# A change to a kernel

A Trainium2 kernel in Tile for eight cores. Each change is traced through the code before it is run; then its result is given, and at the end why.

## The inputs

From the reference program:

~~~python
D_MODEL = 2048
BATCH = 1
SEQ = 256
DEPTH = 1
CONV_WIDTH = D_MODEL // 2
DW_CONV_SIZE = 31
SG_WIDTH = D_MODEL // 2
SG_CHUNK = 128
SG_GROUPS = 8
SG_GROUP_DIM = SG_WIDTH // SG_GROUPS
N_HEADS = D_MODEL // 128
N_KV_GROUPS = 4
HEADS_PER_GROUP = N_HEADS // N_KV_GROUPS
HEAD_DIM = D_MODEL // 32
CMP_BLOCK = 32
CMP_STRIDE = 16
CMP_HIDDEN = 4 * HEAD_DIM
SLC_BLOCK = 64
SLC_TOP_N = 16
WINDOW = 512
NSA_Q_BLOCK = 64
D_FF = 5632
FFN_CONV_SIZE = 3
A_IN = 2 * CONV_WIDTH
B_IN = 2 * SG_WIDTH
Q_IN = N_HEADS * HEAD_DIM
KV_IN = 6 * N_KV_GROUPS * HEAD_DIM
NSA_GATE_IN = 3 * N_HEADS
MERGE_IN = 3 * D_MODEL
N_IN = A_IN + B_IN + Q_IN + KV_IN + NSA_GATE_IN + MERGE_IN
EPS = 1e-6
NEG = -1e30
FORCE = 1e4
kernel_name = "hybrid_conformer_gmlp_nsa_block"
~~~

The reference program's inputs, by name, type and shape, before any split over the cores:

~~~text
x: bfloat16 [1, 256, 2048]
norm_mix_pre: bfloat16 [1, 2048]
norm_mix_post: bfloat16 [1, 2048]
norm_ffn_pre: bfloat16 [1, 2048]
norm_ffn_post: bfloat16 [1, 2048]
w_in: bfloat16 [1, 2048, 12848]
conv_a_w: bfloat16 [1, 31, 1024]
conv_a_b: bfloat16 [1, 1024]
ln_a_g: bfloat16 [1, 1024]
ln_a_b: bfloat16 [1, 1024]
w_a_out: bfloat16 [1, 1024, 2048]
ln_b_g: bfloat16 [1, 1024]
ln_b_b: bfloat16 [1, 1024]
sg_w: bfloat16 [1, 8, 128, 128]
sg_b: bfloat16 [1, 8, 128]
w_b_out: bfloat16 [1, 1024, 2048]
cmp_pe_k: bfloat16 [1, 32, 64]
cmp_w1_k: bfloat16 [1, 32, 64, 256]
cmp_w2_k: bfloat16 [1, 256, 64]
cmp_pe_v: bfloat16 [1, 32, 64]
cmp_w1_v: bfloat16 [1, 32, 64, 256]
cmp_w2_v: bfloat16 [1, 256, 64]
w_c_out: bfloat16 [1, 1024, 2048]
w_o: bfloat16 [1, 2048, 2048]
w_up: bfloat16 [1, 2048, 11264]
ffn_conv_w: bfloat16 [1, 3, 11264]
ffn_conv_b: bfloat16 [1, 11264]
w_down: bfloat16 [1, 5632, 2048]
~~~

## The kernel

This version passes the check below. Parts that the changes do not touch are left out, as marked.

~~~python
import concourse.bass as bass
import concourse.tile as tile
from concourse import mybir
BF = mybir.dt.bfloat16
F32 = mybir.dt.float32
I32 = mybir.dt.int32
ACTF = mybir.ActivationFunctionType
ALU = mybir.AluOpType
AX = mybir.AxisListType
ET = mybir.EngineType
GR = [list(range(8))]
C8 = ("core_a", "core_b", "hbm")
EPS = 1e-6
def input_shard_spec():
    return {
        "w_a_out": (None, None, C8),
        "w_b_out": (None, None, C8),
        "w_c_out": (None, None, C8),
        "w_o": (None, C8, None),
        "w_down": (None, None, C8),
        "sg_w": (None, C8, None, None),
        "sg_b": (None, C8, None),
# ... lines 23 to 34 left out
def kernel(tc, ins, outs):
    nc = tc.nc
    out = outs[0]
    V, S, G, T, SY = nc.vector, nc.scalar, nc.gpsimd, nc.tensor, nc.sync
# ... lines 39 to 43 left out
    with tc.sbuf_pool(name="keep", bufs=1) as P, tc.psum_pool(name="ps", bufs=1) as PS:
        def kt(shape, dt, name):
            return P.tile(shape, dt, name=name)
        def b8(name):
            return P.tile([128, 4096], BF, name=name, tag="b8", bufs=5)
        def psA(shape, dt=F32):
            return PS.tile(shape, dt, name="psA", tag="psA", bufs=4)
        def psB(shape, dt=F32):
            return PS.tile(shape, dt, name="psB", tag="psB", bufs=2)
        def psC(shape, dt=F32):
            return PS.tile(shape, dt, name="psC", tag="psC", bufs=2)
# ... lines 55 to 86 left out
        PRM = kt([128, 35], F32, "PRM")
        fw = [kt([4, 704], BF, f"fw{h}") for h in range(2)]
        FPR = kt([128, 11, 4], F32, "FPR")
        xoT = kt([128, 16, 32], F32, "xoT")
        pbc = kt([128, 256], BF, "pbc")
        gt = kt([128, 3, 2, 256], BF, "gt")
        mg = [kt([128, 2, 128], BF, f"mg{i}") for i in range(2)]
        hist = kt([128, 11, 2], F32, "hist")
        corr = kt([128, 11, 2], F32, "corr")
        def preload(f):
            S.activation(dum[:], epsc[:], f)
        def warm(n):
            p = psC([128, 128])
            for _ in range(n):
                T.matmul(p[:], ones[:], ones[:], start=True, stop=True)
        big = []
        DEPTH = 3
        def ld(o, i, throttle=True):
            d = SY.dma_start(out=o, in_=i)
            if throttle:
                if len(big) >= DEPTH:
                    tc.add_manual_dep(d.ins, big[-DEPTH].ins.name, mybir.DependencyInfo(mybir.DependencyClass.Sync, mybir.DependencyReason.DATA))
                big.append(d)
            return d
        def hold(load, after):
            tc.add_manual_dep(load.ins, after.ins.name, mybir.DependencyInfo(mybir.DependencyClass.Sync, mybir.DependencyReason.DATA))
        EA = tc.sbuf_pool(name="early", bufs=1)
        E = EA.__enter__()
        def et(shape, dt, name):
            return E.tile(shape, dt, name=name)
        MS = tc.manual_schedule()
        with MS, tc.collective(replica_groups=GR, shared_outs=[t[:] for t in shared], sems=30) as cc:
            sem_i = [0]
            def bcast(dst, src, pat, acquire, a2a=False, **kx):
                s = cc.sems[sem_i[0]]
                sem_i[0] += 1
                kw = dict(rearrange=pat) if a2a else dict(repeat=pat)
                inc = cc.remote_dma_broadcast_einops(dst, src, remote_sem=s, **kw, **kx)
                cc.wait_inc(s, inc, acquire=[acquire])
            AGP = "R p f -> S p R f"
# ... lines 127 to 141 left out
            for i in range(2):
                ld(xt[i], x[i * 128:(i + 1) * 128, :], False)
            def colload(t, t0, c0, n, parts=2):
                r = 16 // parts
                for h in range(parts):
                    ld(t[:, h * r:(h + 1) * r, t0:t0 + n], w_in[h * r * 128:(h + 1) * r * 128, bass.ds(c0, n)].rearrange("(k p) c -> p k c", p=128))
                    for _ in range(2):
                        if tiny:
                            ld(*tiny.pop(0), False)
            def w4(name):
                return et([128, 16, 128], BF, name)
# ... lines 153 to 164 left out
            def gload(j):
                t = b8(f"wM{j}")[:].rearrange("p (a b) -> p a b", b=256)
                for h in range(2):
                    d = ld(t[:, 8 * h:8 * h + 8], w_in[1024 * h:1024 * h + 1024, bass.ds(pid * 256 + 6704 + 2048 * j, 256)].rearrange("(k p) c -> p k c", p=128))
                    if j == 0 and h == 0:
                        wM_first.append(d)
                wM[j] = t
# ... lines 172 to 198 left out
            NP = 12
            DV = 14
# ... lines 201 to 209 left out
            S.activation(rst[:, 1, 1:2], ss[:, 2:3], ACTF.Sqrt, scale=1.0 / 2048, bias=epsc[:])
            wb = lambda a, n: PW0[:, a:a + n].unsqueeze(2).broadcast_to([128, n, 128])
            def xnorm(i, h):
                V.tensor_scalar(xn[i][:, 1024 * h:1024 * h + 1024], xt[i][:, 1024 * h:1024 * h + 1024], rst[:, i, 2:3], None, ALU.mult)
            def xtr(i, h):
                pts = []
                for u in range(2):
                    pt = psA([128, 4, 128], BF)
                    for k in range(4):
                        q = 8 * h + 4 * u + k
                        T.transpose(pt[:, k, :], xn[i][:, q * 128:(q + 1) * 128], ident[:])
                    pts.append(pt)
                return pts
            def xev(pt, i, q, eng):
                if eng == "v":
                    V.tensor_tensor(xT[:, q:q + 4, 128 * i:128 * i + 128], pt[:], wb(q, 4), ALU.mult)
                else:
                    for k in range(4):
                        S.activation(xT[:, q + k, 128 * i:128 * i + 128], pt[:, k, :], ACTF.Copy, scale=PW0[:, q + k:q + k + 1])
# ... lines 229 to 271 left out
            def mmT(ps, w, n=16):
                for k in range(n):
                    T.matmul(ps, w(k), xT[:, k, :], start=(k == 0), stop=(k == n - 1))
            def gate_mm(j, i, cs=(0, 1), pg=None, ks=(0, 16)):
                pg = pg or psA([128, 2, 128])
                for c in cs:
                    for k in range(*ks):
                        T.matmul(pg[:, c, :], wM[j][:, k, 128 * c:128 * c + 128], xT[:, k, 128 * i:128 * i + 128], start=(k == 0), stop=(k == 15))
                return j, i, cs, pg
            def gate_ev(j, i, cs, pg):
                c0, c1 = cs[0], cs[-1] + 1
                S.activation(gt[:, j, c0:c1, 128 * i:128 * i + 128], pg[:, c0:c1, :], ACTF.Tanh, scale=0.5)
            def gates(j, i, cs=(0, 1)):
                gate_ev(*gate_mm(j, i, cs))
# ... lines 286 to 290 left out
            S.activation(tg[:], pa[1][:], ACTF.Tanh, scale=0.5)
            mmT(pa[0][:], lambda k: wA[:, k, :])
            hA = et([128, 286], BF, "hA")
            V.memset(hA[:, 0:30], 0.0)
            V.scalar_tensor_tensor(hA[:, 30:286], tg[:], 1.0, pa[0][:], ALU.add, ALU.mult)
            cacc = [et([128, 256], F32, f"cacc{q}") for q in range(2)]
            def vtaps(a, b):
                for k in range(a, b):
                    c = cacc[k % 2]
                    if k < 2:
                        V.tensor_scalar(c[:], hA[:, k:k + 256], hpr[:, k:k + 1], None, ALU.mult)
                    else:
                        V.scalar_tensor_tensor(c[:], hA[:, k:k + 256], hpr[:, k:k + 1], c[:], ALU.mult, ALU.add)
            vtaps(0, 5)
            pc = psA([64, 256])
            mmT(pc[:], lambda k: wC[:, k, :])
            sC = et([64, 8, 4, 15], BF, "sC")
            cv = pc[0:64, :].rearrange("p (n q l) -> p q l n", q=4, l=4)
# ... lines 309 to 311 left out
            for i in range(2):
                for t, fill in ((cmb, -1e30), (cm01, 0.0)):
                    if i == 0:
                        G.memset(t[:], 0.0 if fill else 1.0)
                    G.affine_select(out=t[:, 2 * i:2 * i + 2, :], in_=t[:, 2 * i:2 * i + 2, :], pattern=[[0, 2], [-16, 15]], compare_op=ALU.is_ge, fill=fill, base=128 * i - 31, channel_multiplier=1)
            vtaps(5, 9)
            pp = psC([128, 35], BF)
            T.transpose(pp[:], prow[:], ident[0:35, 0:35])
            V.tensor_copy(PRM[:], pp[:])
            pw = lambda a, n=1: PRM[:, a:a + n]
            hgb = et([128, 2], F32, "hgb")
            V.tensor_scalar(hgb[:], pw(33, 2), 0.5, None, ALU.mult)
            png = psC([128, 2, 48])
            for i in range(2):
                for j in range(2):
                    T.matmul(png[:, i, :], xow[:, j, 128 * i:128 * i + 128], wN[:, j, :], start=(j == 0), stop=(j == 1))
            pkv = psA([128, 256])
            mmT(pkv[:], lambda k: wKV[:, k, :])
            kvs = et([128, 256], BF, "kvs")
            S.copy(kvs[:], pkv[:])
# ... lines 332 to 335 left out
            vtaps(9, DV)
            V.scalar_tensor_tensor(cacc[0][:], cacc[0][:], pw(32), cacc[1][:], ALU.add, ALU.add)
            prw = psC([128, 384])
            T.matmul(prw[:], ones[0:1, :], brow[:], start=True, stop=True)
# ... lines 340 to 395 left out
            for q in range(2):
                d = ld(wo[:, :, 1024 * q:1024 * q + 1024], ins["w_o"][0, :, 1024 * q:1024 * q + 1024].rearrange("(k p) c -> p k c", p=128))
                wo_ld = d if q == 0 else wo_ld
            pu = psA([128, 256])
            mmT(pu[:], lambda k: wU[:, k, :])
            gu = et([128, 256], F32, "gu")
            S.activation(gu[:], pu[:], ACTF.Gelu)
            preload(ACTF.Exp)
            R = et([128, 2, 2, 2], F32, "R")
            V.tensor_reduce(R[:].rearrange("p s b i -> p (s b i)"), stg[:].rearrange("p r f -> p f r"), AX.X, ALU.add)
            V.tensor_scalar(R[:], R[:], 1.0 / 1024, None, ALU.mult)
            vA = et([128, 2, 2], F32, "vA")
            V.scalar_tensor_tensor(vA[:], R[:, 0], -1.0, R[:, 0], ALU.mult, ALU.mult)
            V.scalar_tensor_tensor(vA[:], vA[:], EPS, R[:, 1], ALU.add, ALU.add)
            rm = et([128, 2, 2, 2], F32, "rm")
            nh = et([128, 1], F32, "nh")
            V.memset(nh[:], -0.5)
            G.tensor_tensor(rm[:, 0], vA[:], nh[:].unsqueeze(2).broadcast_to([128, 2, 2]), ALU.pow)
            V.scalar_tensor_tensor(rm[:, 1], R[:, 0], -1.0, rm[:, 0], ALU.mult, ALU.mult)
            S.activation(ngt[:], ngt[:], ACTF.Tanh, scale=0.5)
            V.tensor_scalar(ngt[:], ngt[:], 1.0, 0.5, ALU.add, ALU.mult)
            qs = et([128, 256], BF, "qs")
            qx = et([128, 256], BF, "qx")
            pq = psA([128, 256])
            mmT(pq[:], lambda k: wQ[:, k, :])
            S.mul(qs[:], pq[:], 0.125)
            for h in range(2):
                S.copy(qx[64 * h:64 * h + 64, :], qs[64 - 64 * h:128 - 64 * h, :])
            qd = lambda h, b: (qs if h == b else qx)[64 * b:64 * b + 64, :]
            rs = et([128, 2, 4], F32, "rs")
            nm = et([128, 2, 4], F32, "nm")
            cf = et([128, 2, 4], F32, "cf")
            pr = [et([128, 4, 128 * (i + 1)], BF, f"pr{i}") for i in range(2)]
            pT = [et([128, 4, i + 1, 128], BF, f"pT{i}") for i in range(2)]
            def scores(i, b):
                n = 128 * (i + 1)
                sc = psB([128, 2, n])
                T.matmul(sc[:, :, n - 128:n], ident[:], maskb[:].unsqueeze(1).broadcast_to([128, 2, 128]), start=True, stop=False)
                for h in range(2):
                    for z in range(i + 1):
                        T.matmul(sc[:, h, 128 * z:128 * z + 128], qd(h, b)[:, 128 * i:128 * i + 128], kk[64 * b:64 * b + 64, 128 * z:128 * z + 128], start=False, stop=(h == 1 and z == i))
                V.tensor_reduce(nm[:, i, 2 * b:2 * b + 2], sc[:], AX.X, ALU.max, negate=True)
                for h in range(2):
                    u = 2 * b + h
                    S.activation(pr[i][:, u, :], sc[:, h, :], ACTF.Exp, bias=nm[:, i, u:u + 1], accum_out=rs[:, i, u:u + 1])
            def pscale(i):
                V.reciprocal(cf[:, i, :], rs[:, i, :])
                yield
                V.tensor_tensor(cf[:, i, :].rearrange("p (b h) -> p b h", b=2), cf[:, i, :].rearrange("p (b h) -> p b h", b=2), ngt[:, i, :].rearrange("p (h g) -> p g h", h=2)[:, 1:3, :], ALU.mult)
                yield
                for u in range(4):
                    V.tensor_scalar(pr[i][:, u, :], pr[i][:, u, :], cf[:, i, u:u + 1], None, ALU.mult)
                    yield
            def ptrans(i):
                ptp = psC([128, 4, i + 1, 128], BF)
                for u in range(4):
                    for z in range(i + 1):
                        T.transpose(ptp[:, u, z, :], pr[i][:, u, 128 * z:128 * z + 128], ident[:])
                (V.tensor_copy if i == 0 else S.copy)(pT[i][:], ptp[:])
            pvt = psC([128, 2, 128], BF)
            for z in range(2):
                T.transpose(pvt[:, z, :], vT[:, 128 * z:128 * z + 128], ident[:])
            pb = psA([128, 2, 2, 128])
            for s in range(2):
                for i in range(2):
                    T.matmul(pb[:, s, i, :], rm[:, s, 0, i:i + 1].broadcast_to([128, 128]), identf[:], start=True, stop=True)
            vh = et([128, 2, 128], F32, "vh")
            vb = et([128, 2, 128], BF, "vb")
            for i in range(2):
                G.tensor_scalar(vh[:, i, :], gv[:, i, :], rm[:, 0, 1, i:i + 1], rm[:, 1, 1, i:i + 1], ALU.mult, ALU.add)
            G.tensor_tensor(vh[:], vh[:], gbc.unsqueeze(1).broadcast_to([128, 2, 128]), ALU.mult)
            G.tensor_tensor(vb[:], vh[:], bbc.unsqueeze(1).broadcast_to([128, 2, 128]), ALU.add)
            hz = et([128, 4, 15], F32, "hz")
            V.tensor_reduce(hz[:].rearrange("p a n -> p (a n)"), rcH[:].rearrange("p r f -> p f r"), AX.X, ALU.add)
            th = et([128, 4, 15], F32, "th")
            S.activation(th[:], hz[:], ACTF.Tanh, scale=0.5)
            vt = et([128, 2, 128], BF, "vt")
            V.tensor_copy(vt[:], pvt[:])
            yc = et([128, 256], F32, "yc")
            V.tensor_tensor(yc[:], yy[:, 0, :], pb[:, 0].rearrange("p a b -> p (a b)"), ALU.mult)
            V.tensor_scalar(th[:], th[:], 1.0, 0.5, ALU.add, ALU.mult)
            V.tensor_tensor(yc[:], yc[:], pb[:, 1].rearrange("p a b -> p (a b)"), ALU.add)
            hs = et([128, 4, 15], F32, "hs")
            V.tensor_tensor(hs[:], th[:], hz[:], ALU.mult)
            tA = et([128, 256], F32, "tA")
            S.activation(tA[:], yc[:], ACTF.Tanh, scale=hgb[:, 0:1], bias=hgb[:, 1:2])
            ya = et([128, 256], F32, "ya")
            G.tensor_scalar(ya[:], yc[:], hgb[:, 0:1], hgb[:, 1:2], ALU.mult, ALU.add)
            scores(0, 0)
            hh = et([128, 4, 15], BF, "hh")
            V.tensor_copy(hh[:], hs[:])
            hl = et([128, 2, 15], BF, "hl")
            V.tensor_tensor(hl[:], hs[:, 0:2], hh[:, 0:2], ALU.subtract)
            scores(0, 1)
            ptw = psC([128, 128], BF)
            T.transpose(ptw[:], sgw[:], ident[:])
            sgT = et([128, 128], BF, "sgT")
            V.tensor_tensor(sgT[:], ptw[:], mask01[:], ALU.mult)
            g00 = gate_mm(0, 0, (0,))
            pkc = psC([64, 15])
            for t in range(2):
                for z, h_ in enumerate((hh, hl)):
                    T.matmul(pkc[:], w2[:, 0, t, :], h_[:, t, :], start=(t == 0 and z == 0), stop=(t == 1 and z == 1))
            pvc = psC([15, 64])
            for t in range(2):
                T.matmul(pvc[:], hh[:, 2 + t, :], w2[:, 1, t, :], start=(t == 0), stop=(t == 1))
            kcs = et([64, 1], F32, "kcs")
            V.tensor_reduce(kcs[:], pkc[:], AX.X, ALU.add)
            V.tensor_scalar(kcs[:], kcs[:], 1.0 / 15, None, ALU.mult)
            kc = et([64, 15], BF, "kc")
            V.tensor_scalar(kc[:], pkc[:], kcs[:], None, ALU.subtract)
            vc = et([15, 64], BF, "vc")
            S.copy(vc[:], pvc[:])
            gate_mm(0, 0, (1,), g00[3])
            aact = et([128, 256], BF, "aact")
            V.scalar_tensor_tensor(aact[:], tA[:], 1.0, ya[:], ALU.add, ALU.mult)
            bcast(Ag[:], aact[:], AGP, Ag[:])
            scc = psC([128, 2, 2, 15])
            for i in range(2):
                for h in range(2):
                    T.matmul(scc[:, i, h, :], qd(h, 0)[:, 128 * i:128 * i + 128], kc[:], start=True, stop=True)
            gate_ev(0, 0, (0, 1), g00[3])
            s1 = et([128, 4, 15], F32, "s1")
            m1 = et([128, 4], F32, "m1")
            e1 = et([128, 4, 15], F32, "e1")
            pcm = et([128, 4, 15], BF, "pcm")
            p0, p1 = pscale(0), pscale(1)
            nxt = lambda p: next(p, None)
            nxt(p0)
            V.tensor_tensor(s1[:], scc[:].rearrange("p i h n -> p (i h) n"), cmb[:], ALU.add)
            nxt(p0)
            V.tensor_reduce(m1[:], s1[:], AX.X, ALU.max)
            nxt(p0)
            V.tensor_tensor(s1[:], s1[:], m1[:].unsqueeze(2).broadcast_to([128, 4, 15]), ALU.subtract)
            S.activation(e1[:], s1[:], ACTF.Exp)
            for _ in range(4):
                nxt(p0)
            scores(1, 0)
            V.tensor_tensor(e1[:], e1[:], cm01[:], ALU.mult)
            V.tensor_reduce(m1[:], e1[:], AX.X, ALU.add)
            scores(1, 1)
            V.tensor_scalar(m1[:], m1[:], 1e-30, None, ALU.max)
            pf = psA([128, 2, 128])
            for i in range(2):
                T.matmul(pf[:, i, :], vb[:, i, :], sgT[:], start=True, stop=True)
            fs = et([128, 2, 128], F32, "fs")
            bact = et([128, 256], BF, "bact")
            gates(1, 0, (0,))
            V.reciprocal(m1[:], m1[:])
            V.tensor_tensor(m1[:].rearrange("p (i h) -> p i h", i=2), m1[:].rearrange("p (i h) -> p i h", i=2), ngt[:].rearrange("p i (h g) -> p i g h", h=2)[:, :, 0, :], ALU.mult)
            V.tensor_tensor(pcm[:], e1[:], m1[:].unsqueeze(2).broadcast_to([128, 4, 15]), ALU.mult)
            V.tensor_tensor(fs[:], pf[:], sgb.unsqueeze(1).broadcast_to([128, 2, 128]), ALU.add)
            V.tensor_tensor(bact[:], fs[:].rearrange("p a b -> p (a b)"), gu[:], ALU.mult)
            bcast(Bg[:], bact[:], AGP, Bg[:])
            ptrans(0)
            for _ in range(7):
                nxt(p1)
            gates(1, 0, (1,))
            ptc = psC([15, 4, 128], BF)
            for u in range(4):
                T.transpose(ptc[:, u, :], pcm[:, u, :], ident[:])
            pTc = et([15, 4, 128], BF, "pTc")
            V.tensor_copy(pTc[:], ptc[:])
            gates(0, 1, (0,))
            ptrans(1)
            gates(2, 0)
            po = psA([128, 256])
            for i in range(2):
                for h in range(2):
                    o = po[64 * h:64 * h + 64, 128 * i:128 * i + 128]
                    for b in range(2):
                        for z in range(i + 1):
                            T.matmul(o, vt[:, z, 64 * b:64 * b + 64], pT[i][:, 2 * b + h, z, :], start=(b == 0 and z == 0), stop=False)
                    T.matmul(o, vc[:], pTc[:, 2 * i + h, :], start=False, stop=True)
            oT = et([128, 256], BF, "oT")
            o_done = S.copy(oT[:], po[:])
            hold(wo_ld, o_done)
            bcast(Cg[:], oT[:], AGP, Cg[:])
            EA.__exit__(None, None, None)
            LA = tc.sbuf_pool(name="late", bufs=1, reuse_waits="tile")
            L = LA.__enter__()
            def lt(shape, dt, name, **k):
                return L.tile(shape, dt, name=name, **k)
            small = []
            xob = b8("xo")
            xo = xob[0:32, 0:2048]
            for i in range(2):
                small.append((xo[16 * i:16 * i + 16, :], x[bass.ds(pid * 16 + 128 * i, 16), :]))
            for h in range(2):
                small.append((fw[h][0:3, :], ins["ffn_conv_w"][0, :, bass.ds(pid * 704 + 5632 * h, 704)]))
                small.append((fw[h][3:4, :], ins["ffn_conv_b"][:, bass.ds(pid * 704 + 5632 * h, 704)]))
            small.append((pbc[:], ins["norm_ffn_post"][0].partition_broadcast(128)))
            wu = lt([128, 16, 1408], BF, "wu")
            wul = {}
            for tag, c0, o0, n, parts in (("ga", 0, 0, 448, 4), ("va", 5632, 768, 384, 4), ("gb", 448, 448, 256, 2), ("vb", 5632 + 384, 1152, 256, 2), ("vm", 5632 + 640, 704, 64, 1)):
                r = 16 // parts
                for q in range(parts):
                    wul[tag, q] = ld(wu[:, r * q:r * q + r, o0:o0 + n], w_up[128 * r * q:128 * r * (q + 1), bass.ds(pid * 704 + c0, n)].rearrange("(k p) c -> p k c", p=128))
                    if (tag, q) == ("ga", 1):
                        for _ in range(6):
                            ld(*small.pop(0), False)
                    elif tag == "va" and small:
                        ld(*small.pop(0), False)
            hold(wul["ga", 0], o_done)
            GI = {"a": 0, "b": 1, "c": 2}
            G_ = {"a": Ag, "b": Bg, "c": Cg}
            def branch_mm(i, n):
                p = psA([128, 2, 128])
                for c in range(2):
                    for k in range(8):
                        T.matmul(p[:, c, :], wxo[n][:, k, 128 * c:128 * c + 128], G_[n][:, k, 128 * i:128 * i + 128], start=(k == 0), stop=(k == 7))
                return p
            def branch_ev(i, n, p):
                m = lt([128, 2, 128], F32, f"m{n}", tag=f"m{n}", bufs=2)
                V.scalar_tensor_tensor(m[:], gt[:, GI[n], :, 128 * i:128 * i + 128], 1.0, p[:], ALU.add, ALU.mult)
                return m
            def branch_out(i, n):
                return branch_ev(i, n, branch_mm(i, n))
            sndb = b8("snd")
            snd = [sndb[:, 2048 * i:2048 * i + 2048].rearrange("p (s j t) -> p s j t", s=8, t=16) for i in range(2)]
            def wo_ev(i, jq, p):
                dst = snd[i][:, :, 4 * jq:4 * jq + 4, :].rearrange("p s j t -> p j s t")
                src = p[:].rearrange("p j (s t) -> p j s t", s=8)
                if jq % 2 == 0:
                    return S.mul(dst, src, 0.5)
                else:
                    return V.tensor_scalar(dst, src, 0.5, None, ALU.mult)
            def wo_all(i, before):
                pw1 = [psA([128, 4, 128]) for _ in range(4)]
                for c in range(2):
                    before(c)
                    for jq in range(4):
                        for jj in range(4):
                            j = 4 * jq + jj
                            T.matmul(pw1[jq][:, jj, :], wo[:, c, 128 * j:128 * j + 128], mg[i][:, c, :], start=(c == 0 and jj == 0), stop=(c == 1 and jj == 3))
                for jq in range(4):
                    e = wo_ev(i, jq, pw1[jq])
                return e
            def wo_first():
                for jq in range(4):
                    p = psA([128, 4, 128])
                    for jj in range(4):
                        j = 4 * jq + jj
                        for k in range(2):
                            T.matmul(p[:, jj, :], wo[:, k, 128 * j:128 * j + 128], mg[0][:, k, :], start=(k == 0), stop=(k == 1))
                    e = wo_ev(0, jq, p)
                return e
            def wo_send(i):
                bcast(rcv[i][:], snd[i].rearrange("p s j t -> p s (j t)"), A2P, rcv[i][:], a2a=True)
            bc16 = lambda a: a.unsqueeze(2).broadcast_to([128, 16, 16])
            bcj = lambda a: a.unsqueeze(1).broadcast_to([128, 16, 16])
            st = [dict() for _ in range(2)]
            def sum_mm(i):
                st[i]["mx"] = mx = psB([128, 16, 16])
                for r in range(8):
                    T.matmul(mx[:].rearrange("p a b -> p (a b)"), ident[:], rcv[i][:, r, :], start=(r == 0), stop=(r == 7))
            def sum_ev(i):
                d = st[i]
                d["xw"] = xw = lt([128, 16, 16], F32, f"xw{i}")
                V.tensor_tensor(xw[:], d["mx"][:], bc16(pw(0, 16)), ALU.mult)
                d["sq"] = sq = lt([128, 16, 16], BF, f"sq{i}")
                S.activation(sq[:], d["mx"][:], ACTF.Square)
            def norm_sum(i):
                sum_mm(i)
                sum_ev(i)
            def stat_mm(i, n):
                p = psC([128, 16])
                for j in range(16):
                    T.matmul(p[:], ones[:], st[i][n][:, j, :], start=(j == 0), stop=(j == 15))
                st[i]["p" + n] = p
            def rstd(i, n, name):
                r = lt([128, 16], F32, name)
                q = lt([128, 16], F32, name + "q")
                S.activation(r[:], st[i]["p" + n][:], ACTF.Sqrt, scale=1.0 / 2048, bias=epsc[:])
                V.reciprocal(q[:], r[:])
                return q
            def norm_post(i):
                d = st[i]
                r1 = rstd(i, "sq", f"r1{i}")
                d["x1"] = x1 = lt([128, 16, 16], F32, f"x1{i}")
                V.tensor_tensor(x1[:], d["xw"][:], bcj(r1[:]), ALU.mult)
                V.tensor_tensor(x1[:], x1[:], xoT[:, :, 16 * i:16 * i + 16], ALU.add)
                d["sq2"] = sq2 = lt([128, 16, 16], BF, f"sq2{i}")
                S.activation(sq2[:], x1[:], ACTF.Square)
                d["hw"] = hw = lt([128, 16, 16], F32, f"hw{i}")
                (V if i == 0 else G).tensor_tensor(hw[:], x1[:], bc16(pw(16, 16)), ALU.mult)
            def norm_pre(i):
                d = st[i]
                r2 = rstd(i, "sq2", f"r2{i}")
                h2 = lt([128, 16, 16], BF, f"h2{i}")
                e = V.tensor_tensor(h2[:], d["hw"][:], bcj(r2[:]), ALU.mult)
                if i == 0:
                    hold(wul["va", 3], e)
                bcast(Hg[i][:].rearrange("p r j t -> p r (j t)"), h2[:].rearrange("p j t -> p (j t)"), AGP, Hg[i][:])
            def send_x1(i):
                d = st[i]
                x1b = lt([128, 8, 32], BF, f"x1b{i}")
                S.copy(x1b[:], d["x1"][:].rearrange("p (s j) t -> p s (j t)", s=8))
                bcast(X1g[i][:].rearrange("p r j t -> p r (j t)"), x1b[:], A2P, X1g[i][:], a2a=True)
            m = {}
            def half_ba(i):
                m[i] = branch_out(i, "a")
                b = branch_out(i, "b")
                V.tensor_tensor(m[i][:], m[i][:], b[:], ALU.add)
            def half_c(i):
                c = branch_out(i, "c")
                V.tensor_tensor(mg[i][:], c[:], m[i][:], ALU.add)
            half_ba(0)
            gates(0, 1, (1,))
            half_c(0)
            gates(1, 1, (0,))
            hold(wul["ga", 2], wo_first())
            wo_send(0)
            gates(1, 1, (1,))
            gates(2, 1)
            preload(ACTF.Sqrt)
            norm_sum(0)
            pxo = psC([128, 16, 32], BF)
            for k in range(16):
                T.transpose(pxo[:, k, :], xo[:, 128 * k:128 * k + 128], ident[0:32, 0:32])
            V.tensor_copy(xoT[:], pxo[:])
            pfw = psA([128, 11, 4], BF)
            for h in range(2):
                for j in range(5):
                    T.transpose(pfw[:, 5 * h + j, :], fw[h][:, 128 * j:128 * j + 128], ident[0:4, 0:4])
                T.transpose(pfw[64 * h:64 * h + 64, 10, :], fw[h][:, 640:704], ident[0:4, 0:4])
            stat_mm(0, "sq")
            V.tensor_copy(FPR[:], pfw[:])
            a1 = branch_mm(1, "a")
            norm_post(0)
            b1 = branch_mm(1, "b")
            stat_mm(0, "sq2")
            c1 = [psA([128, 128]) for _ in range(2)]
            for c in range(2):
                for k in range(8):
                    T.matmul(c1[c][:], wxo["c"][:, k, 128 * c:128 * c + 128], Cg[:, k, 128:256], start=(k == 0), stop=(k == 7))
            m[1] = branch_ev(1, "a", a1)
            b = branch_ev(1, "b", b1)
            V.tensor_tensor(m[1][:], m[1][:], b[:], ALU.add)
            norm_pre(0)
            mc = lt([128, 2, 128], F32, "mc", tag="mc", bufs=2)
            def merge_c(c):
                V.scalar_tensor_tensor(mc[:, c, :], gt[:, 2, c, 128:256], 1.0, c1[c][:], ALU.add, ALU.mult)
                V.tensor_tensor(mg[1][:, c, :], mc[:, c, :], m[1][:, c, :], ALU.add)
            hold(wul["gb", 1], wo_all(1, merge_c))
            wo_send(1)
            send_x1(0)
            wd = [b8(f"wd{q}")[:].rearrange("p (r j c) -> p r j c", r=8, c=256) for q in range(2)]
            wde = b8("wde")
            wd2 = wde[:, 0:2048].rearrange("p (r c) -> p r c", c=256)
            wdm = wde[:, 2048:3072].rearrange("p (q c) -> p q c", c=256)
            wdn = ins["w_down"][0]
            for q in range(2):
                for r in range(8):
                    ld(wd[q][:, r], wdn[704 * r + 256 * q:704 * r + 256 * q + 256, :].rearrange("(j p) c -> p j c", p=128), r % 4 == 0)
            wv = wdn.rearrange("(r q) c -> q r c", q=704)
            ld(wd2, wv[512:640])
            for r in range(8):
                ld(wdm[16 * r:16 * r + 16], wdn[704 * r + 640:704 * r + 704, :].rearrange("(q p) c -> p q c", p=16), False)
            fsl = lambda h, j, a: FPR[:, 5 * h + j, a:a + 1]
            def up_mm(i, j, gap=None):
                p = [psA([128, 128]) for _ in range(2)]
                for h in range(2):
                    if h and gap:
                        gap()
                    for k in range(16):
                        w = wu[:, k, 768 * h + 128 * j:768 * h + 128 * j + 128]
                        T.matmul(p[h][:], w, Hg[i][:, :, k, :], start=(k == 0), stop=(k == 15))
                return p
            def mix_mm(i):
                p = psA([128, 128])
                for k in range(16):
                    T.matmul(p[:], wu[:, k, 640:768], Hg[i][:, :, k, :], start=(k == 0), stop=(k == 15))
                return p
            side = [iter(())]
            def tick():
                next(side[0], None)
            def tap0(y, p, f, hd):
                S.activation(y, p, ACTF.Identity, bias=f(3), scale=f(2))
                if hd is not None:
                    S.copy(hd, p[:, 126:128])
            def tap12(y, p, f, c):
                V.scalar_tensor_tensor(y[:, 1:128], p[:, 0:127], f(1), y[:, 1:128], ALU.mult, ALU.add)
                tick()
                V.scalar_tensor_tensor(y[:, 2:128], p[:, 0:126], f(0), y[:, 2:128], ALU.mult, ALU.add)
                tick()
                if c is not None:
                    G.tensor_tensor(y[:, 0:2], y[:, 0:2], c, ALU.add)
            def up_conv(i, j, p, mid=None):
                y = [lt([128, 128], F32, f"y{h}", tag=f"y{h}", bufs=5) for h in range(2)]
                for h in range(2):
                    tap0(y[h][:], p[h][:], lambda a: fsl(h, j, a), hist[:, 5 * h + j, :] if i == 0 else None)
                for h in range(2):
                    tap12(y[h][:], p[h][:], lambda a: fsl(h, j, a), corr[:, 5 * h + j, :] if i == 1 else None)
                    if h == 0 and mid:
                        mid()
                return y, lt([128, 128], F32, "t", tag="t", bufs=5)
            def up_act(y, t, o):
                S.activation(t[:], y[0][:], ACTF.Silu)
                V.tensor_tensor(o, t[:], y[1][:], ALU.mult)
                tick()
            def mix_conv(i, p):
                y = lt([128, 128], F32, "ym", tag="ym", bufs=2)
                f = lambda a: FPR[:, 10, a:a + 1]
                tap0(y[:], p[:], f, hist[:, 10, :] if i == 0 else None)
                tap12(y[:], p[:], f, corr[:, 10, :] if i == 1 else None)
                t = lt([128, 128], F32, "tm", tag="tm", bufs=2)
                return y, t
            def mix_act(i, y, t):
                S.activation(t[64:128, :], y[0:64, :], ACTF.Silu)
                am = lt([128, 128], BF, "am", tag="am", bufs=2)
                V.tensor_tensor(am[64:128, :], t[64:128, :], y[64:128, :], ALU.mult)
                bcast(acm[i][:], am[64:128, :], "R (q p) f -> S (R p) q f", acm[i][:], sizes={"p": 16})
            ats = {}
            def finish(i, j, y, t):
                if j == "m":
                    mix_act(i, y, t)
                    return
                if j == 4:
                    at = lt([128, 128], BF, "at4", tag="at4", bufs=2)
                    up_act(y, t, at[:])
                    bcast(ac2[i][:], at[:], AGP, ac2[i][:])
                    return
                if j % 2 == 0:
                    ats[i, j // 2] = lt([128, 2, 128], BF, "at", tag="at", bufs=3)
                at = ats[i, j // 2]
                up_act(y, t, at[:, j % 2, :])
                if j % 2 == 1:
                    bcast(act[i][j // 2][:], at[:].rearrange("p j t -> p (j t)"), AGP, act[i][j // 2][:])
            x1t = []
            x1ps = [lt([128, 2, 8, 16], BF, f"x1p{i}") for i in range(2)]
            def x1_tokens(i):
                x1p = x1ps[i]
                px = psC([128, 256], BF)
                for j in range(2):
                    T.transpose(px[:, 128 * j:128 * j + 128], x1p[:, j].rearrange("p r t -> p (r t)"), ident[:])
                t = lt([128, 256], F32, f"x1t{i}")
                S.copy(t[:], px[:])
                x1t.append(t)
            order = [0, 1, 2, 3, "m", 4]
            pend = []
            def up_tile(i, j, mid=None, flush=1, gap=None, half=None):
                p = mix_mm(i) if j == "m" else up_mm(i, j, gap)
                if mid:
                    mid()
                y, t = mix_conv(i, p) if j == "m" else up_conv(i, j, p, half)
                while len(pend) >= flush:
                    finish(*pend.pop(0))
                pend.append((i, j, y, t))
            def second_norm():
                norm_pre(1)
                send_x1(1)
            up_tile(0, 0, None, 9)
            up_tile(0, 1, lambda: stat_mm(1, "sq"), 9, lambda: norm_sum(1), lambda: norm_post(1))
            up_tile(0, 2, lambda: stat_mm(1, "sq2"), 1, None, second_norm)
            up_tile(0, 3)
            for j in ("m", 4):
                up_tile(0, j)
            finish(*pend.pop())
            f0, f1 = FPR[:, :, 0], FPR[:, :, 1]
            ctmp = lt([128, 11], F32, "ctmp")
            V.tensor_tensor(corr[:, :, 1], f0, hist[:, :, 1], ALU.mult)
            V.tensor_tensor(ctmp[:], f1, hist[:, :, 1], ALU.mult)
            V.tensor_tensor(corr[:, :, 0], f0, hist[:, :, 0], ALU.mult)
            V.tensor_tensor(corr[:, :, 0], corr[:, :, 0], ctmp[:], ALU.add)
            for i in range(2):
                G.tensor_copy(x1ps[i][:], X1g[i][:].rearrange("p r j t -> p j r t"))
            def down(i):
                p = psB([128, 256])
                first = [True]
                def mm(l, r, last=False):
                    T.matmul(p[:], l, r, start=first[0], stop=last)
                    first[0] = False
                for q in range(2):
                    a = act[i][q][:].rearrange("p r (j t) -> p r j t", j=2)
                    for r in range(8):
                        for j in range(2):
                            mm(a[:, r, j, :], wd[q][:, r, j, :])
                for q in range(4):
                    mm(acm[i][:, q, :], wdm[:, q, :])
                for r in range(8):
                    mm(ac2[i][:, r, :], wd2[:, r, :], r == 7)
                stD = lt([128, 1], F32, f"stD{i}")
                jk = lt([128, 256], F32, f"jk{i}")
                e = S.activation(jk[:], p[:], ACTF.Square, accum_out=stD[:])
                if i == 1:
                    hold(store(0, 0, 128), e)
                bcast(stDg[i][:], stD[:], AGP, stDg[i][:])
                z = lt([128, 256], F32, f"z{i}")
                V.tensor_tensor(z[:], p[:], pbc[:], ALU.mult)
                return z
            def store(i, a, n, eng=SY):
                return eng.dma_start(out=out[0, 128 * i + a:128 * i + a + n, :].rearrange("t (r c) -> t r c", r=8), in_=Fg[i][a:a + n])
            def down_rstd():
                b = lt([128, 1], I32, "rDb")
                q = lt([128, 4], F32, "rDq")
                v, t = q[:, 0:1], q[:, 1:2]
                V.tensor_reduce(v, stDg[0][:].rearrange("p r s -> p s r"), AX.X, ALU.add)
                yield
                V.tensor_scalar(v, v, 1.0 / 2048, EPS, ALU.mult, ALU.add)
                yield
                V.tensor_scalar(b[:], v.bitcast(I32), -0.5, 1597463007.0, ALU.mult, ALU.add)
                yield
                y = b[:].bitcast(F32)
                for it in range(2):
                    V.tensor_tensor(t, y, y, ALU.mult)
                    yield
                    V.scalar_tensor_tensor(t, t, -0.5, v, ALU.mult, ALU.mult)
                    yield
                    V.scalar_tensor_tensor(q[:, 2 + it:3 + it], t, 1.5, y, ALU.add, ALU.mult)
                    yield
                    y = q[:, 2 + it:3 + it]
                rD0.append(y)
            rD0 = []
            def down_out(i, z):
                if i == 0:
                    r = rD0[0]
                else:
                    rD = lt([128, 3], F32, f"rD{i}")
                    V.tensor_reduce(rD[:, 0:1], stDg[i][:].rearrange("p r s -> p s r"), AX.X, ALU.add)
                    S.activation(rD[:, 1:2], rD[:, 0:1], ACTF.Sqrt, scale=1.0 / 2048, bias=epsc[:])
                    V.reciprocal(rD[:, 2:3], rD[:, 1:2])
                    r = rD[:, 2:3]
                fb = lt([128, 256], BF, f"fb{i}")
                V.scalar_tensor_tensor(fb[:], z[:], r, x1t[i][:], ALU.mult, ALU.add)
                pieces = [(0, 128, None)] if i == 0 else [(0, 32, SY), (32, 32, S), (64, 32, SY), (96, 32, S)]
                for a, n, eng in pieces:
                    bcast(Fg[i][a:a + n], fb[a:a + n], AGP, Fg[i][a:a + n])
                    if eng:
                        store(i, a, n, eng)
            up_tile(1, 0)
            up_tile(1, 1, lambda: x1_tokens(0))
            up_tile(1, 2, lambda: x1_tokens(1))
            up_tile(1, 3)
            finish(*pend.pop())
            z0 = down(0)
            up_tile(1, "m")
            side[0] = down_rstd()
            up_tile(1, 4)
            finish(*pend.pop())
            for _ in side[0]:
                pass
            preload(ACTF.Sqrt)
            down_out(0, z0)
            down_out(1, down(1))
            LA.__exit__(None, None, None)
~~~

## The check

Each version is built for the chip and then run in the instruction-level simulator with its race detector on. The run must end, and the outputs must be finite and agree with the reference within bounds. A version can fail by a data race, a semaphore race, a deadlock, NaN or inf, wrong values, a read of memory that it has not written, or a refusal by the build. The simulator fills memory that was never written with NaN and refuses most reads of bytes that still belong to an earlier tile. Tile gives a tile its slot at its first write; tiles of one tag take their slots in the order in which the code first writes them, while other ready work may be reordered; a deadlock over slots is found when the kernel is built.

## Change 1, to the kernel above

~~~diff
--- before.py
+++ after.py
@@ -585,9 +585,9 @@
                 small.append((fw[h][0:3, :], ins["ffn_conv_w"][0, :, bass.ds(pid * 704 + 5632 * h, 704)]))
                 small.append((fw[h][3:4, :], ins["ffn_conv_b"][:, bass.ds(pid * 704 + 5632 * h, 704)]))
             small.append((pbc[:], ins["norm_ffn_post"][0].partition_broadcast(128)))
-            wu = lt([128, 16, 1408], BF, "wu")
+            wu = lt([128, 16, 1472], BF, "wu")
             wul = {}
-            for tag, c0, o0, n, parts in (("ga", 0, 0, 448, 4), ("va", 5632, 768, 384, 4), ("gb", 448, 448, 256, 2), ("vb", 5632 + 384, 1152, 256, 2), ("vm", 5632 + 640, 704, 64, 1)):
+            for tag, c0, o0, n, parts in (("ga", 0, 0, 448, 4), ("va", 5632, 768, 384, 4), ("gb", 448, 448, 256, 2), ("vb", 5632 + 384, 1152, 320, 2)):
                 r = 16 // parts
                 for q in range(parts):
                     wul[tag, q] = ld(wu[:, r * q:r * q + r, o0:o0 + n], w_up[128 * r * q:128 * r * (q + 1), bass.ds(pid * 704 + c0, n)].rearrange("(k p) c -> p k c", p=128))
@@ -678,11 +678,12 @@
                 d["sq2"] = sq2 = lt([128, 16, 16], BF, f"sq2{i}")
                 S.activation(sq2[:], x1[:], ACTF.Square)
                 d["hw"] = hw = lt([128, 16, 16], F32, f"hw{i}")
-                (V if i == 0 else G).tensor_tensor(hw[:], x1[:], bc16(pw(16, 16)), ALU.mult)
-            def norm_pre(i):
+                G.tensor_tensor(hw[:], x1[:], bc16(pw(16, 16)), ALU.mult)
+            def norm_pre(i, mid=lambda: None):
                 d = st[i]
                 r2 = rstd(i, "sq2", f"r2{i}")
                 h2 = lt([128, 16, 16], BF, f"h2{i}")
+                mid()
                 e = V.tensor_tensor(h2[:], d["hw"][:], bcj(r2[:]), ALU.mult)
                 if i == 0:
                     hold(wul["va", 3], e)
@@ -732,11 +733,14 @@
             m[1] = branch_ev(1, "a", a1)
             b = branch_ev(1, "b", b1)
             V.tensor_tensor(m[1][:], m[1][:], b[:], ALU.add)
-            norm_pre(0)
             mc = lt([128, 2, 128], F32, "mc", tag="mc", bufs=2)
+            def gate_c(c):
+                V.scalar_tensor_tensor(mc[:, c, :], gt[:, 2, c, 128:256], 1.0, c1[c][:], ALU.add, ALU.mult)
             def merge_c(c):
-                V.scalar_tensor_tensor(mc[:, c, :], gt[:, 2, c, 128:256], 1.0, c1[c][:], ALU.add, ALU.mult)
+                if c:
+                    gate_c(c)
                 V.tensor_tensor(mg[1][:, c, :], mc[:, c, :], m[1][:, c, :], ALU.add)
+            norm_pre(0, lambda: gate_c(0))
             hold(wul["gb", 1], wo_all(1, merge_c))
             wo_send(1)
             send_x1(0)
@@ -848,6 +852,8 @@
             up_tile(0, 0, None, 9)
             up_tile(0, 1, lambda: stat_mm(1, "sq"), 9, lambda: norm_sum(1), lambda: norm_post(1))
             up_tile(0, 2, lambda: stat_mm(1, "sq2"), 1, None, second_norm)
+            for q in range(2):
+                G.tensor_copy(wu[:, 8 * q:8 * q + 8, 704:768], wu[:, 8 * q:8 * q + 8, 1408:1472])
             up_tile(0, 3)
             for j in ("m", 4):
                 up_tile(0, j)
~~~

### Trace

1. The hunks in order.
   - `wu` grows from 1408 to 1472 columns. The `vm` load goes and `vb` widens from 256 to 320.
   - `norm_post`: `hw` of half 0 moves from V to G.
   - `norm_pre` gains `mid`, called before the V write of `h2`.
   - `gate_c` is split from `merge_c`. `gate_c(0)` runs inside `norm_pre(0)`, on `mc`, `gt`, `c1[0]`.
   - Two `G.tensor_copy` move `wu` columns 1408:1472 to 704:768, after `up_tile(0, 2, ...)`.

2. Column map of `wu`. `ga` fills 0:448 and `gb` 448:704. `va` fills 768:1152 from source 5632+0. `vb` fills 1152 to 1152+320 = 1472, from source 5632+384 to 5632+704. For core 7 the source end is 7·704+6336 = 11264 = 2·5632, the last column, so the source is in bounds. Columns 704:768 are no longer loaded. Destination 1408:1472 takes value columns 640 to 703, which `vm` formerly put at 704:768.

3. Who reads 704:768 before the copy? `up_mm` reads `768 * h + 128 * j`.
   - j=0: 0:128 and 768:896.
   - j=2: 256:384 and 1024:1152.
   - j=4: 512:640 and 1280:1408.
   
   None touches 704:768 or 1408:1472. Only `mix_mm` reads `wu[:, k, 640:768]`. Its first call is `up_tile(0, "m")`, after the copies in the code. Half 1's `mix_mm(1)` is later still. No unwritten column is read.

4. Do the copies cover every k? With `parts=2`, r = 8, so `vb` q=0 writes k 0 to 7 and q=1 writes 8 to 15. The copies take `8 * q:8 * q + 8`, the same halves. Each operand is [128, 8, 64] bf16 in SBUF with distinct ranges, so source and destination never overlap. GpSimd may copy in SBUF; no PSUM is involved. Tile's dependencies are DMA write → G read, and G write → PE read. Both accesses go through the tile `wu`, so Tile emits the waits. Each Q7 core handles its own 16 partitions, and nothing crosses cores between the two copies.

5. Could the copy on G stall something its own load needs? It waits for `vb` 0 and 1. On the SY queue these follow `gb` 1, held on `wo_all(1, ...)`, and the throttle ties each to a load three back. `wo_all` needs `mg[1]`, `wo` and the gates, all from earlier code. On G the copy stands after `second_norm`. The broadcasts of `act[0][0]` are also earlier: `up_tile(0, 2)` has flush 1, so it finishes tiles 0 and 1. Later G work, such as `act[0][1]`, waits for the copy, but no `vb` load waits for that work, here or on another core. No cycle.

6. Does removing `vm` strand a wait? The printed `hold` calls on `wul` loads name `ga` 0, `ga` 2, `va` 3 and `gb` 1, all still in `wul`. The `small` list has 2+4+1 = 7 entries: six popped at (`ga`, 1), one at the first `va`. The `big` list is one shorter, so `wd` loads depend on nearer `vb` loads, each an earlier entry of the same queue. Nothing is lost.

7. `hw` on G: operands are `x1`, `PRM[:, 16:32]` and `hw`, all fp32 in SBUF, the operation that half 1 already needs there. `x1` comes from V, and `h2` on V now waits for G. Does G sit behind something that waits for `h2`? The broadcast of `h2` is emitted after it; before `hw` on G comes `wo_send(0)`, whose result `x1` needs anyway. If the receive wait sits on G, it is met without `hw`. The order holds.

8. `gate_c(0)` before `h2`: it reads `gt[:, 2, 0, 128:256]`, written by `gates(2, 1)` earlier, and `c1[0]`, whose eight matmuls precede it in the code. It writes `mc[:, 0, :]`, fp32 SBUF, with one PSUM tensor input `c1[0]`, the only one allowed on VectorE. `merge_c(0)` then skips the gate and adds `mc[:, 0]` to `m[1][:, 0]`; `merge_c(1)` calls `gate_c(1)` first. Each half is gated exactly once. The tag `mc` has two buffers: the first was written by `half_c(0)`, the second here, and no third exists.

9. Does delaying `h2` behind `c1` close a loop? `e` of `h2` holds `va` 3. `c1` needs `wxo["c"]`, `Cg` and psA slots. Their allocation is earlier in the code, and the loads behind `va` 3 on SY are `gb`, `vb` and `wd`, none read by `c1`. The line that loads `wxo` is left out, but it must stand before `half_ba(0)` and `half_c(0)`, which read `wxo` before this point. No cycle.

10. psA slots: `a1`, `b1`, `c1[0]`, `c1[1]` fill four. `wo_all` first writes `pw1[0..3]` during c=0, and `pw1[3]` must take `c1[1]`'s slot, released by `gate_c(1)`, which is emitted after that write. Is that a deadlock? V's queue is `gate_c(0)`, `h2`, add 0, `gate_c(1)`, add 1. None reads `pw1`, so V reaches `gate_c(1)` while PE waits, then PE goes on. Releasing `c1[0]` earlier only frees a slot sooner. The wait of `h2` for `hw` on G and, through the reciprocal that gives `r2`, for the Sqrt on ScalarE does not pass through `pw1`: `r2` needs `stat_mm(0, "sq2")`, issued before `c1`. This closes.

11. Space: `wu` grows by 16·64·2 = 2048 bytes per partition. The late pool is sizeable: `wu` 47104 bytes plus roughly 38 KiB of other tiles. The keep and early tiles are partly left out, so the total cannot be formed, and a refusal for space remains a residual risk. The late pool reuses early space under `reuse_waits="tile"`, so shifted addresses carry their own waits; all early accesses stand before `EA.__exit__`.

12. Values: the mix tile sees the same columns in the same order, `hw` is the same fp32 product on another engine, and the gate arithmetic is unchanged. The riskiest new access is `mix_mm`'s read of 704:768, now fed by the G copies. It is closed by their position before `up_tile(0, "m")` and by their k ranges matching `vb`'s halves. No race, wait cycle or unwritten read was found; only the unprinted SBUF sum stays open. A pass is forecast.

Verdict before the run: it passes the check (chance of passing: 85 in 100).

### Result

The version passed the check.

## Why change 1 passed

A near version deadlocked:

~~~text
concourse.bass_interp.DeadlockException: Deadlock detected!
Core 0, ins I-1036, InstDMACopy from kernel.py::105 deadlocked waiting for instruction I-1388, InstTensorTensor from kernel.py::689 to complete in instruction I-1036
Core 0, ins I-1037, InstDMACopy from kernel.py::105 deadlocked waiting for instruction I-1036, InstDMACopy from kernel.py::105 to start in instruction I-1037
Core 0, ins I-1038, InstDMACopy from kernel.py::105 deadlocked waiting for instruction I-1433, InstTensorScalarPtr from kernel.py::624 to complete in instruction I-1038
[cut]
~~~

From that version to this one:

~~~diff
--- before.py
+++ after.py
@@ -592,6 +592,4 @@
                 for q in range(parts):
                     wul[tag, q] = ld(wu[:, r * q:r * q + r, o0:o0 + n], w_up[128 * r * q:128 * r * (q + 1), bass.ds(pid * 704 + c0, n)].rearrange("(k p) c -> p k c", p=128))
-                    if tag == "vb":
-                        G.tensor_copy(wu[:, r * q:r * q + r, 704:768], wu[:, r * q:r * q + r, 1408:1472])
                     if (tag, q) == ("ga", 1):
                         for _ in range(6):
@@ -855,4 +853,6 @@
             up_tile(0, 1, lambda: stat_mm(1, "sq"), 9, lambda: norm_sum(1), lambda: norm_post(1))
             up_tile(0, 2, lambda: stat_mm(1, "sq2"), 1, None, second_norm)
+            for q in range(2):
+                G.tensor_copy(wu[:, 8 * q:8 * q + 8, 704:768], wu[:, 8 * q:8 * q + 8, 1408:1472])
             up_tile(0, 3)
             for j in ("m", 4):
~~~

The easiest place to break is the pair of `G.tensor_copy` on `wu`. They wait for both `vb` loads. On the SY queue those follow `va` 3, held by `hold(wul["va", 3], e)` until `h2` is done, and `gb` 1, held on `wo_all(1, merge_c)`. This change also moves `hw` of half 0 to `G.tensor_tensor`, and `h2` reads `hw`. So `hw` must stand before the copies on GpSimd. Here it does: `norm_post(0)` is written well before them, because they follow `up_tile(0, 2, ...)`.

The near version issued the copies inside the load loop, ahead of `norm_post(0)`. The cycle is copy, `vb`, `va` 3, `h2`, `hw`, then the copy at the head of GpSimd's queue. The message fits: I-1036, a load, waits for I-1388, an InstTensorTensor from line 689. By the hunk headers `h2` is written at line 687 here, and the near version has two more lines above it, so I-1388 is `h2`. I-1037 waits for I-1036 to start. I-1038 waits for I-1433, an InstTensorScalarPtr from line 624, which counted the same way is the VectorE line of `wo_ev`; the hold on `gb` 1 names the last of these in `wo_all`. The printed part is cut before any GpSimd line, so that link comes from the code and from the repair, which moves only the two copies.

The deciding rule: inside `tc.manual_schedule()` without `engines=`, every engine issues its instructions in the order written, so an instruction that has to wait holds up everything written after it on its engine. On a chip the near order would likely hang too; not run.

The trace in hindsight. The forecast was right. Step 5 decided it: the copies stand after `second_norm`, and "no `vb` load waits for that work". It followed only the hold on `gb` 1; the hold on `va` 3, through `h2` to `hw` on G, is the shorter chain and the one whose load heads the message. Step 7 placed `hw` on G but did not join it to the copies.

Step 6 is false in "`wd` loads depend on nearer `vb` loads": with `vm` gone the first throttled `wd` load is tied to `gb` 1 and the next two to `vb` 0 and `vb` 1, each one load earlier than before, which is still safe. Step 11 is a little high in "roughly 38 KiB of other tiles": the printed late tiles other than `wu` add up to about 37460 bytes, 36.6 KiB, before padding. Step 9 rested on the left-out `wxo` load, step 11 on left-out keep and early tiles. The pass settles both doubts for the build and the simulator: space suffices and no cycle forms.

To carry over. When a change puts a copy that waits for a late load on an in-order engine, follow every hold on the loads ahead of it in the queue, and check that no work those holds need is issued later on the same engine.
